# A change to a kernel

A Trainium2 kernel in raw Bass. Each change is traced through the code before it is run; then its result is given, and at the end why.

## The inputs

From the reference program:

~~~python
D_MODEL = 1024
BATCH = 1
SEQ = 256
DEPTH = 2
CHUNK = 64
Q_BLOCK = 128
MLA_HEADS = 8
MLA_NOPE = 64
MLA_ROPE = 32
MLA_V = 64
Q_LORA = 384
KV_LORA = 256
ROPE_THETA = 10000.0
SB_HEADS = 8
SB_DIM = 64
C_HEADS = 16
C_DIM = 64
LEFT_CHUNKS = 8
BAND = (LEFT_CHUNKS + 1) * CHUNK
REL_CLIP = 256
D_FF = -(-8 * D_MODEL // (3 * 256)) * 256
EVEN_IN = Q_LORA + KV_LORA + MLA_ROPE + 3 * SB_HEADS * SB_DIM
MIX_EVEN = MLA_HEADS * MLA_V + SB_HEADS * SB_DIM
MIX_ODD = C_HEADS * C_DIM
N_EVEN = (DEPTH + 1) // 2
N_ODD = DEPTH // 2
RMS_EPS = 1e-6
DEPTH_2 = 1
HEAD_DIM = 64
W_BR = D_MODEL // 2
N_BRANCH = 3
H_A = W_BR // HEAD_DIM
MOBA_BLOCK = 256
MOBA_TOPK = 3
MOBA_QCHUNK = 32
DIL_PAIRS = ((128, 1), (512, 4), (2048, 16))
N_DIL = len(DIL_PAIRS)
H_B = W_BR // HEAD_DIM
DIL_QCHUNK = 64
H_C = W_BR // HEAD_DIM
KV_C = 2
SWA_WINDOW = 128
N_BUCKETS = 32
REL_MAX_DIST = 2048
H_TOT = H_A + N_DIL * H_B + H_C
OFF_A = 0
OFF_B = H_A
OFF_C = H_A + N_DIL * H_B
EPS = 1e-6
def setup_inputs(seed=0):
    out = dict(first_inputs(seed))
    for name, value in second_inputs(seed + 1).items():
        if name != "x":
            out[name + "_2"] = value
    return out
def setup_inputs(seed=0):
    import zlib
    import numpy as np
    out = dict(_drawn_inputs(seed))
    spreads = {}
    factors = {'ev_g_cq': 8.0,
     'ev_g_ckv': 6.355,
     'od_rel_bias': 4.66,
     'ln_g_2': 8.0,
     'qk_g_2': 8.0,
     'sinks_2': 189.834,
     'rel_bias_2': 2.863}
    for name, (base, spread) in spreads.items():
        noise = np.random.default_rng([zlib.crc32(name.encode()), seed]).standard_normal(out[name].shape)
        drawn = base * np.exp(spread * noise) if base else spread * noise
        out[name] = __import__('jax').numpy.asarray(drawn.astype(out[name].dtype))
    for name, factor in factors.items():
        out[name] = (out[name] * factor).astype(out[name].dtype)
    return out
~~~

## The kernel

This version passes the check below. Parts that the changes do not touch are left out, as marked.

~~~python
import math
from contextlib import ExitStack
import numpy as np
import concourse.bass as bass
from concourse import mybir
P = 128
TB = 2
S = TB * P
D = 1024
KT = D // P
FF = 2816
FT = 256
# ... lines 13 to 15 left out
HD = 64
# ... lines 17 to 30 left out
class Ordinals:
    def __init__(self):
# ... lines 33 to 35 left out
        self.pair = 0
        self.turn = 0
# ... lines 38 to 43 left out
def build_program(nc, x, w_in0, w_uq, w_ukv, w_out0, w_qkv, rel_band, w_out1, w_gate, w_up, w_down, g_final,
# ... lines 45 to 48 left out
    class_rows = nc.dram_tensor("class_rows", [16, S - 1], f32, kind="Internal").ap()
    scale_rows = nc.dram_tensor("scale_rows", [S], f32, kind="Internal").ap()
    stat_rows = [nc.dram_tensor(f"stat_rows{i}", [S, 16], f32, kind="Internal").ap() for i in range(2)]
    ctx = ExitStack()
    with ctx:
        def sb(name, shape, dt=f32):
            return ctx.enter_context(nc.sbuf_tensor(name, shape, dt))
        def sem(name):
            return ctx.enter_context(nc.semaphore(name))
        h = sb("h", [P, TB, D])
        uT_hi = sb("uT_hi", [P, KT, S], f32r)
        uT_lo = sb("uT_lo", [P, KT, S], f32r)
        oT_hi = sb("oT_hi", [P, KT, S], f32r)
        oT_lo = sb("oT_lo", [P, KT, S], f32r)
# ... lines 63 to 65 left out
        bias = sb("bias", [P, 4, 8, S])
# ... lines 67 to 70 left out
        heads = sb("heads", [P, TB, 40, HD])
# ... lines 72 to 74 left out
        m_chunk = sb("m_chunk", [P, S])
# ... lines 76 to 91 left out
        flat_bias = bias[:, :, :, :].rearrange("p a b c -> p (a b c)")
        flat_heads = heads[:, :, :, :].rearrange("p a b c -> p (a b c)")
# ... lines 94 to 103 left out
        keeps = [flat_bias[:, 768 * i:768 * i + 768].rearrange("p (j c) -> p j c", j=2) for i in range(2)]
        sticks = [flat_bias[:, 768 * i:768 * i + 768].rearrange("p (j c) -> p j c", j=2) for i in (2, 3)]
        kT_mla = flat_bias[:, 4352:6400].rearrange("p (t c) -> p t c", t=4)
        k_rot = flat_bias[:, 6400:6464].rearrange("p (b c) -> p b c", b=TB)
        cq = flat_bias[:, 6528:7296].rearrange("p (b c) -> p b c", b=TB)
        ckv = flat_bias[:, 7296:7808].rearrange("p (b c) -> p b c", b=TB)
        q_mla = flat_heads[:, 0:1536].rearrange("p (b n c) -> p b n c", b=TB, c=MLA_QK)
        k_mla = flat_heads[:, 1536:3072].rearrange("p (b n c) -> p b n c", b=TB, c=MLA_QK)
        v_mla = flat_heads[:, 3072:4096].rearrange("p (b c) -> p b c", b=TB)
        window_kvs = flat_bias[:, 5632:6144].rearrange("p (b c) -> p b c", b=TB)
        swish = flat_bias[:, 2048:5120].rearrange("p (i b c) -> p i b c", i=3, b=TB)
        branch_out = flat_logit[:, 0:1024].rearrange("p (b c) -> p b c", b=TB)
        rot_t = flat_heads[:, 4096:4608].rearrange("p (b n c) -> p b n c", b=TB, c=32)
        m_strict = flat_heads[:, 4608:4864]
        head_outs = heads[:, 0:TB, 32:36, :].rearrange("p t n d -> p t (n d)")
        window_outs = flat_bias[:, 5120:5120 + 2 * S].rearrange("p (t c) -> p t c", t=2)
        ones = flat_heads[:, 4864:5120]
        onehot = flat_heads[0:32, 1792:1792 + REL]
        rel_f = flat_heads[0:40, 0:REL]
        dist_m = flat_heads[0:40, 384:384 + REL]
        thin = flat_heads[0:40, 1024:1024 + P]
        acc = [ctx.enter_context(nc.psum_tensor(f"acc{i}", [P, 512], f32)) for i in range(4)]
        pair_ps = ctx.enter_context(nc.psum_tensor("pair_ps", [P, 2, 512], f32))
        turn_ps = ctx.enter_context(nc.psum_tensor("turn_ps", [P, 2, 512], f32))
        qkT_ps, out_ps = acc[2], acc[3][:, :]
        turn_banks = [turn_ps[:, 0, :], turn_ps[:, 1, :]]
        pair_banks = [pair_ps[:, 0, :], pair_ps[:, 1, :]]
        acc_banks = [acc[0][:, :], acc[1][:, :]]
        stream_banks = {norm: pair_banks + ([acc[0][:, :], acc[2][:, :]] if norm in (FFN0, FFN1) else turn_banks)
# ... lines 133 to 135 left out
        side_banks = [acc[2][:, :], acc[3][:, :]]
# ... lines 137 to 141 left out
        def branch_banks(i, half):
            return acc[2:4] if (i, half) != (0, 0) else acc[0:2]
        groups = ("last", "classes")
# ... lines 145 to 148 left out
        def out_bank(kind, t):
            if kind in groups:
                return acc[3][:, S * (t % 2):S * (t % 2) + S]
            if kind in ("sb", "band"):
                return two_outs(t - t % 2)[:, S * (t % 2):S * (t % 2) + S]
            return pair_banks[t % 2] if kind == "mla" else out_ps
        def two_outs(t):
            return acc[3][:, :] if t < 4 else pair_banks[t // 2 - 2]
# ... lines 157 to 201 left out
        out_read = sem("out_read")
        out_copied = sem("out_copied")
# ... lines 204 to 226 left out
        def block_cols(kind, blk):
            return slice(P * blk, P * blk + P) if kind == "classes" else key_cols(blk)[0]
        def prob_width(kind):
            return 256 if kind == "classes" else 384
# ... lines 231 to 236 left out
        def back(cols):
            return slice(S - cols.stop, S - cols.start)
        block = ctx.enter_context(nc.Block())
        @block.sync
        def _(sp):
# ... lines 242 to 244 left out
            def load(parts):
                since(sp, lo_done, n.unit - (RING - 1))
                for dst, src in parts:
                    sp.dma_start(dst, src).then_inc(raw_full[n.slot], 32 // len(parts))
# ... lines 249 to 265 left out
            def down_unit(layer, c):
                src = w_down[layer][bass.ds(c * FT, FT), :].rearrange("(k p) c -> p k c", p=P)
                load([(view(2, D), src)])
# ... lines 269 to 320 left out
            for c0 in (6656, 7936):
                chunk_units(w_in2, KT, slice(c0, c0 + 512), 512)
            for i in range(3):
                for half in range(2):
                    c0 = 8448 + D * i + 512 * half
# ... lines 326 to 334 left out
        def _(pool):
# ... lines 336 to 338 left out
            for dst, src in ((onehot[:, :], bucket_onehot), (dist_m, dist_mask)):
                pool.dma_start(dst, src).then_inc(tables, 16)
            pool.wait_ge(raw_full[1], 32)
            for dst, src in ((m_strict[:, :], strict_mask),
                             (m_chunk[:, :], chunk_mask), (cs[:, :, :, :], rope),
                             (sink[:, :], sinks.partition_broadcast(P))):
                pool.dma_start(dst, src).then_inc(consts, 16)
# ... lines 346 to 349 left out
            pool.dma_start(class_rows[:, P - 1:S - 1], thin[16:32, :]).then_inc(rel_stored, 16)
# ... lines 351 to 365 left out
            for g in range(2, 4):
                pool.wait_ge(unit_used, FFN_UNITS[1] + 2 + 7 * g)
                pool.dma_start(bias[:, g, :, 0:P], bass.AP(class_rows.tensor, 8 * (g - 2) * (S - 1),
                                                           [[1, P], [S - 1, 8], [1, P]])).then_inc(bias_full[g], 16)
# ... lines 370 to 387 left out
        def _(pe):
# ... lines 389 to 414 left out
            def chunk_unit(x_hi, x_lo, kts, width, first, last, between=None, banks=acc[0:2], reads=0):
                pe.wait_ge(lo_done, n.unit + 1)
                parts = unit_parts(len(kts), width)
                for blk in range(TB):
                    if between:
                        between(blk)
                    if first and reads is not None:
                        since(pe, acc_read, (n.chunk - reads) * 2 + (blk - 1))
                    done = half_unit(banks[blk][:, 0:width], x_hi, x_lo, kts, parts, blk, first, last)
                    if blk == 0 and last:
# ... lines 425 to 427 left out
                if last:
                    n.chunk = n.chunk + 1
            def unit_in_halves(kt0, between=None):
                count = kt0 // 4 + 1
                for k0, ready in ((0, first_lo), (2, lo_done)):
# ... lines 433 to 436 left out
                    for blk in range(TB):
                        last = kt0 + k0 == 6
                        done = half_unit(acc[blk][:, :], uT_hi, uT_lo, range(kt0 + k0, kt0 + k0 + 2), parts, blk,
                                         kt0 + k0 == 0, last)
                        if last and blk == 0:
# ... lines 442 to 444 left out
            def chunk(x_hi, x_lo, nkt, width, x_kt=0, banks=acc[0:2], reads=0):
# ... lines 446 to 449 left out
            def proj_half(kts, blk, first, last, ahead=0):
# ... lines 451 to 454 left out
                for k, kt in enumerate(kts):
                    xh, xl = oT_hi[:, kt, tokens(blk)], oT_lo[:, kt, tokens(blk)]
                    for i, (xp, wp) in enumerate(((xh, wh), (xh, wl), (xl, wh))):
                        for half in range(2):
                            done = mm(acc[2 * blk + half][:, :], xp, wp[:, k, 512 * half:512 * half + 512],
                                      start=first and k == 0 and i == 0, stop=last and k == 1 and i == 2)
                if blk == 0 and last:
# ... lines 462 to 465 left out
            def proj_unit(kts, first, last):
                for blk in range(TB):
                    proj_half(kts, blk, first, last)
            def turn(tile, nkt, banks):
                for k in range(nkt):
                    for blk in range(TB):
                        c0 = (k % 2) * S + blk * P
                        done = transpose(banks[k // 2][:, c0:c0 + P], tile(k, blk), ident[:, :])
# ... lines 474 to 476 left out
            def turn_part(norm, blk, part):
                for kt in range(4 * part, 4 * part + 4):
                    c0 = (kt % 2) * S + blk * P
                    done = transpose(stream_banks[norm][kt // 2][:, c0:c0 + P], h[:, blk, P * kt:P * kt + P], ident[:, :])
                    if blk == 1 and kt % 2:
                        done.then_inc(turned, 1)
            def keep_busy(times):
                for _ in range(times):
                    mm(acc[3][:, 0:P], ones[:, 0:P], ones[:, 0:P], start=True, stop=True)
# ... lines 486 to 496 left out
            def closing_unit(kt0, ahead=0, norm=None):
# ... lines 498 to 500 left out
                def piece(blk, half):
                    for k, kt in enumerate((kt0, kt0 + 1)):
                        xh, xl = oT_hi[:, kt, tokens(blk)], oT_lo[:, kt, tokens(blk)]
                        for j, (xp, wp) in enumerate(((xh, wh), (xh, wl), (xl, wh))):
                            done = mm(acc[2 * blk + half][:, :], xp, wp[:, k, 512 * half:512 * half + 512],
# ... lines 506 to 531 left out
            def turn_tokens(t, bank):
                for i in range(4):
                    src = qkv[:, i // 2, i % 2, P * (t % 4):P * (t % 4) + P]
                    done = transpose(bank[:, P * i:P * i + P], src, ident[:, :])
                done.then_inc(qkT_done, 1)
                n.turn = n.turn + 1
            def turn_heads(tile, t, bank):
# ... lines 539 to 541 left out
                n.turn = n.turn + 1
            def logits(kind, t, pair0, turn0):
                if kind in groups:
                    if t < 2:
                        pe.wait_ge(qkT_read, turn0 + (2, 4)[t])
# ... lines 547 to 549 left out
                else:
                    pe.wait_ge(qkT_read, turn0 + (t + 1))
# ... lines 552 to 559 left out
                for j in range(2):
                    if kind == "mla":
                        q, k = [tile[0:MLA_QK, t, S * j:S * j + S] for tile in (qkT, kT_mla)]
                    else:
                        q, k = [qkT[HD * j:HD * j + HD, t % 4, S * i:S * i + S] for i in range(2)]
                    mm(logit_tile(kind, t)[:, j, 0:128], q[:, 0:128], k[:, 0:128], start=True, stop=True)
                    if kind == "classes":
# ... lines 567 to 587 left out
            def value_columns(t, blk, c0):
                if n.window:
                    c0 = P + HD * (t % 4 // 2)
                    return window_kvs[:, blk, c0:c0 + HD]
                return qkv[:, 2, blk, c0:c0 + HD]
            def values(kind, t, pair0):
# ... lines 594 to 602 left out
                for blk in range(TB):
                    for j in range(2):
                        c0 = P * (t % 4) + HD * j
                        v = v_mla[:, blk, c0:c0 + HD] if kind == "mla" else value_columns(t, blk, c0)
                        if kind == "classes":
# ... lines 608 to 610 left out
                        done = mm(bank[HD * j:HD * j + HD, P * blk:S], v,
                                  prT[:, t % 2, j, S * blk:S * blk + S - P * blk],
                                  start=blk == 0, stop=blk == 1, skip_group_check=True)
                done.then_inc(out_done, 1)
            def turn_outputs(half, pair0, outs):
                pe.wait_ge(out_copied, pair0 + 2 * (half + 1) - 16)
                pe.wait_ge(out_read, pair0 + 2 * half)
                for t in range(2):
                    for blk in range(TB):
                        done = transpose(acc[2][:, S * t + P * blk:S * t + P * blk + P], outs[:, t, P * blk:P * blk + P],
                                         ident[:, :])
                done.then_inc(out_turned, 2)
            def two_logits(kind, t, pair0, turn0):
                for i in range(2):
                    logits(kind, t + i, pair0, turn0)
            def two_values(kind, t, pair0):
                for i in range(2):
                    values(kind, t + i, pair0)
            def first_group():
                chunk(uT_hi, uT_lo, KT, 512)
                chunk(uT_hi, uT_lo, KT, 512, banks=acc[2:4], reads=None)
                chunk(uT_hi, uT_lo, KT, 512, reads=1)
            def project(widths, middle, end, classes=False):
                n.classes = classes
# ... lines 635 to 641 left out
                        end(s)
                        s += 1
                n.classes = False
            def first_turns(qk):
# ... lines 646 to 667 stand in the diff
                        two_logits(kind, 2, pair0, turn0)
                        pe.wait_ge(acc_read, copied)
                        two_values(kind, 0, pair0)
                    if s == 3:
# ... lines 672 to 677 stand in the diff
                n.pair = pair0 + 4
            def project_last_and_attend(kind, copied):
                pair0, turn0 = n.pair, n.turn - 2
                def middle(s):
                    if s == 0:
                        for t in range(2, 4):
                            turn_tokens(t, qk_banks[t])
                    if s == 2:
                        turn_probs(kind, 1, pair0)
# ... lines 687 to 692 stand in the diff
                        two_logits(kind, 2, pair0, turn0)
                        pe.wait_ge(acc_read, copied)
                        two_values(kind, 0, pair0)
                    if s == 3:
# ... lines 697 to 714 stand in the diff
                        two_logits(kind, 2, pair0, turn0)
                        pe.wait_ge(acc_read, copied)
# ... lines 717 to 723 stand in the diff
                def end(s):
                    if s == 0:
                        pe.wait_ge(qk_ready, qk)
                        pe.wait_ge(keys_spread, 1)
                        for t in range(4):
                            turn_tokens(t, qk_banks[t])
                    if s == 2:
# ... lines 731 to 736 stand in the diff
                n.pair = pair0 + 4
            def halves(x_hi, x_lo, kts, width, first, last, between):
                def run(blk):
                    for step in between[blk]:
                        step()
                chunk_unit(x_hi, x_lo, kts, width, first, last, run)
# ... lines 743 to 745 left out
            def output_piece(kt0, i, blk, halves=(0, 1), first=False, last=False):
# ... lines 747 to 750 left out
                for k, kt in enumerate((kt0, kt0 + 1)):
                    xh, xl = oT_hi[:, kt, tokens(blk)], oT_lo[:, kt, tokens(blk)]
                    for j, (xp, wp) in enumerate(((xh, wh), (xh, wl), (xl, wh))):
                        for half in halves:
                            done = mm(acc[2 * blk + half][:, :], xp, wp[:, k, 512 * half:512 * half + 512],
                                      start=first and k == 0 and j == 0, stop=last and k == 1 and j == 2)
                return done
            def band_mixer():
                pair0, turn0, copied = n.pair, n.turn, 2 * n.chunk
                def turned(t, after):
                    def run():
                        pe.wait_ge(acc_read, copied + after)
                        since(pe, qkT_read, turn0 + t)
                        turn_tokens(t, qkT_ps[:, :])
                    return run
                def logs(t):
                    return lambda: logits("band", t, pair0, turn0)
                def probs(t):
                    return lambda: turn_probs("band", t, pair0)
                def vals(t):
                    def run():
                        pe.wait_ge(acc_read, copied + (6 if t < 4 else 12))
# ... lines 773 to 783 left out
                pe.wait_ge(qkT_read, turn0 + 8)
                pe.wait_ge(lo_done, n.unit + 1)
                output_piece(0, 0, 1, first=True)
# ... lines 787 to 791 left out
                output_piece(0, 0, 0, first=True).then_inc(unit_used, 1)
# ... lines 793 to 800 left out
                n.pair = pair0 + 8
                pe.wait_ge(out_read, n.pair)
                closing_unit(6, 3, FFN1)
            def first_mixer():
                def distances():
                    pe.wait_ge(tables, 32)
                    pe.wait_ge(gains_full, 32)
                    mm(acc[2][0:40, 0:REL], tabT[:, :], onehot[:, :], start=True, stop=True).then_inc(tab_done, 1)
                def stick_turns(t0, copied):
                    def run():
                        pe.wait_ge(acc_read, copied)
# ... lines 812 to 827 left out
                def turn_cq():
                    pe.wait_ge(acc_read, 4)
                    pe.wait_ge(qkT_read, 2)
                    turn(lambda k, blk: cq[:, blk, P * k:P * k + P], 3, side_banks)
                def turn_ckv():
                    pe.wait_ge(acc_read, 8)
                    pe.wait_ge(qkT_read, 3)
                    turn(lambda k, blk: ckv[:, blk, P * k:P * k + P], 2, side_banks)
# ... lines 836 to 851 left out
                def out_piece(i, blk, halves=(0, 1), first=False, last=False):
                    return output_piece(order[i], i, blk, halves, first, last)
# ... lines 854 to 874 left out
                out_piece(0, 1, first=True)
# ... lines 876 to 878 left out
                out_piece(0, 0, first=True).then_inc(unit_used, 1)
# ... lines 880 to 902 left out
                n.pair = 8
                pe.wait_ge(out_read, 8)
                closing_unit(2, 3, FFN0)
            def swiglu(norm):
# ... lines 907 to 918 left out
                def turn_hidden(c):
                    pe.wait_ge(u_ready, n0 + c + 1)
                    since(pe, turned_lo, b0 + c)
                    turn(lambda k, blk: hid[:, blk, P * k:P * k + P], 2, turn_banks)
                def down(c, first, last):
                    pe.wait_ge(turned_lo, b0 + c + 1)
                    proj_unit((0, 1), first, last)
                def step(c, first):
# ... lines 927 to 929 left out
                    down(c - 1, first, False)
                def last_step(c):
# ... lines 932 to 937 left out
                    for k in range(2):
# ... lines 939 to 941 left out
                        for xp, wp in ((xh, wh), (xh, wl), (xl, wh)):
                            for half in range(2):
                                done = mm(acc[2 + half][:, :], xp, wp[:, k, 512 * half:512 * half + 512],
# ... lines 945 to 959 left out
            turn_input()
            first_mixer()
            swiglu(MIX1)
# ... lines 963 to 971 stand in the diff
                pe.wait_ge(u_ready, n.written)
                o = heads[:, :, HEAD0[i]:HEAD0[i] + 8, :].rearrange("p b n d -> p b (n d)")
                turn(lambda k, blk: o[:, blk, P * k:P * k + P], 4, banks)
            def turn_full():
                pe.wait_ge(logit_read, n.pair + 4)
                turn_branch(0, pair_banks)
            n.window = True
            gates_and_attend("last", 11, 60, turn_full)
            def merged_tile(kt0):
                return lambda k, blk: merged[:, blk, P * (kt0 + k):P * (kt0 + k) + P]
            for i in range(3):
                if i:
                    turn_branch(i, turn_banks)
                for half in range(2):
# ... lines 986 to 988 left out
                    if step == 1:
                        pe.wait_ge(out_read, n.pair)
                    pe.wait_ge(turned_lo, n.bank)
                    if i == 2 and half == 1:
                        pe.wait_ge(gated, 5)
                        turn(merged_tile(0), 4, turn_banks)
# ... lines 995 to 1002 left out
            turn(merged_tile(4), 4, pair_banks)
# ... lines 1004 to 1008 left out
        def _(act):
            n = Ordinals()
            n.classes = False
# ... lines 1012 to 1016 left out
            act.add_instruction(mybir.InstLoadActFuncSet(
                name=nc.get_next_instruction_name(), engine=mybir.EngineType.Activation,
                act_func_set_id=LN_EXP_TABLES, ins=[], outs=[]))
# ... lines 1020 to 1030 left out
            def slot_step(width=UNIT, ahead_exists=True):
                if ahead_exists:
                    round_unit(2, width)
                next_slot()
# ... lines 1035 to 1041 left out
            def split_banks(dst, kt0, nkt, banks, norm=None):
                for k0 in range(0, nkt, 2):
                    m = min(2, nkt - k0)
                    act.wait_ge(turned, n.bank + 1)
                    if norm is None:
                        done = activation(dst[:, kt0 + k0:kt0 + k0 + m, :].rearrange("p k t -> p (k t)"),
                                          banks[k0 // 2][:, 0:m * S], ACT.Copy)
                    else:
                        for k in range(k0, k0 + m):
                            c = GAIN_COL[norm] + k + (kt0 if norm not in (CQ, CKV) else 0)
                            done = activation(dst[:, kt0 + k, :], banks[k0 // 2][:, (k - k0) * S:(k - k0 + 1) * S],
# ... lines 1053 to 1080 left out
            def scale_of(blk, sign=1):
                if n.classes:
# ... lines 1083 to 1085 left out
            def copy_block(blk, copies):
# ... lines 1087 to 1090 left out
                for i, (dst, src, func, scale) in enumerate(copies):
                    done = activation(dst, src, func, scale=scale)
# ... lines 1093 to 1099 left out
            def plain(dst, width=512, banks=acc[0:2]):
                return lambda blk: [(dst(blk), banks[blk][:, 0:width], ACT.Copy, scale_of(blk))]
            def copy_pair(t):
                bank = qk_banks[t]
                act.wait_ge(qkT_done, n.turn + 1)
                activation(qkT[:, t, 0:S], bank[:, 0:S], ACT.Copy, scale=g_now[:, 0:1])
                activation(qkT[:, t, S:2 * S], bank[:, S:2 * S], ACT.Copy,
                           scale=g_now[:, 1:2]).then_inc(qkT_read, 1)
                n.turn = n.turn + 1
# ... lines 1109 to 1125 left out
            def copy_probs(t, pair0, kind):
                act.wait_ge(prT_done, pair0 + (t + 1))
                width = prob_width(kind)
                activation(prT[:, t % 2, 0, 0:width], prob_tile(kind, t)[:, 0, 0:width], ACT.Copy).then_inc(prT_act, 1)
            def round_outputs(kind, t, pair0, kt0):
                act.wait_ge(out_done, pair0 + (t + 1))
                activation(oT_hi[:, kt0 + t, :], out_bank(kind, t)[:, 0:S], ACT.Copy).then_inc(out_hi, 1)
# ... lines 1133 to 1136 left out
            def project(chunks, early=0):
                s = 0
                later = None
                for done in chunks:
                    for _ in range(2):
                        if s >= early:
                            slot_step()
                        if later:
                            later()
                        later = None
                        s += 1
                    later = done()
            def copy_outputs(kind, half, pair0, outs):
                act.wait_ge(out_done, pair0 + 2 * (half + 1))
                dst, src = outs, acc[3][:, :].rearrange("p (t c) -> p t c", t=2)
                if kind == "classes":
                    dst, src = outs.rearrange("p t (i c) -> p t c i", c=TB), acc[3][:, :].rearrange("p (t c i) -> p t c i", t=2, c=TB)
                activation(dst, src, ACT.Copy).then_inc(out_copied, 2)
            def group_gains(gains):
                link(activation(g_now[:, :], g_col[:, gains:gains + 2], ACT.Copy))
            def project_and_attend(chunks, kind, head0, gains, classes):
# ... lines 1158 to 1167 stand in the diff
                def second():
                    exponentiate(kind, 1, pair0, head0)
                    copy_probs(0, pair0, kind)
                later = chunks[0](second)
                slot_step()
                later()
                copy_probs(1, pair0, kind)
                slot_step()
                exponentiate(kind, 2, pair0, head0)
                def fourth():
                    exponentiate(kind, 3, pair0, head0)
                    copy_outputs(kind, 0, pair0, head_outs)
                    copy_probs(2, pair0, kind)
                later = chunks[1](fourth)
                slot_step()
                later()
                copy_probs(3, pair0, kind)
                copy_outputs(kind, 1, pair0, head_outs)
                slot_step()
                chunks[2]()
                n.classes = False
                n.pair = pair0 + 4
            def project_last_and_attend(chunks, kind, head0, gains):
                pair0 = n.pair
                group_gains(gains)
                for t in range(2):
                    copy_pair(t)
                slot_step()
                for t in range(2, 4):
                    copy_pair(t)
# ... lines 1198 to 1202 left out
                later = chunks[0](second)
                slot_step(1024)
                later()
# ... lines 1206 to 1208 left out
                def fourth():
                    exponentiate(kind, 3, pair0, head0)
                    copy_outputs(kind, 0, pair0, head_outs)
                later = chunks[1](fourth)
# ... lines 1213 to 1215 left out
                later()
                def third_values():
                    copy_outputs(kind, 1, pair0, head_outs)
                next_slot()
                later = chunks[2](third_values)
                later()
                round_unit(1)
                n.pair = pair0 + 4
            def gates_and_attend(chunks, kind, head0, gains, after_gates, branch_turned):
                pair0 = n.pair
                group_gains(gains)
                slot_step()
                for t in range(4):
# ... lines 1229 to 1250 stand in the diff
                chunks[2]()
                n.pair = pair0 + 4
            def copy_part(blk, copies):
                copy_block(blk, copies)
                if blk == 1:
                    n.chunk = n.chunk + 1
            def heads_copy(half):
                def run(blk):
                    dst = qkv[:, 0:2, blk, 256 * half:256 * half + 256]
                    copy_part(blk, [(dst, acc[blk][:, :].rearrange("p (i c) -> p i c", i=2), ACT.Copy,
                                     scale_of(blk))])
                return run
            def v_copy(blk):
                copy_part(blk, [(qkv[:, 2, blk, :], acc[blk][:, :], ACT.Copy, scale_of(blk))])
            def turned_copy(dst, bank):
                act.wait_ge(qkT_done, n.turn + 1)
                activation(dst, bank[0:dst.shape[0], :], ACT.Copy).then_inc(qkT_read, 1)
                n.turn = n.turn + 1
            def band_mixer():
                pair0 = n.pair
# ... lines 1271 to 1276 left out
                def outs(t):
# ... lines 1278 to 1305 left out
                outs(0)
# ... lines 1307 to 1317 left out
                outs(2)
# ... lines 1319 to 1331 left out
                outs(4)
# ... lines 1333 to 1336 left out
                outs(6)
                n.pair = pair0 + 8
                slot_step()
            def first_mixer():
                def cq_copy(blk):
                    copy_part(blk, [(cq[:, blk, :], acc[blk][:, 0:384], ACT.Copy, scale_of(blk))])
                def ckv_copy(blk):
                    copy_part(blk, [(ckv[:, blk, :], acc[blk][:, 0:256], ACT.Copy, scale_of(blk)),
                                    (k_rot[:, blk, :], acc[blk][:, 256:288], ACT.Copy, scale_of(blk))])
                def uq_copy(i):
                    def run(blk):
                        copy_part(blk, [(q_mla[:, blk, 4 * i:4 * i + 4, :].rearrange("p n c -> p (n c)"),
                                         acc[blk][:, 0:384], ACT.Copy, scale_of(blk))])
                    return run
                def ukv_copy(i):
                    def run(blk):
                        src = acc[blk][:, :].rearrange("p (n c) -> p n c", c=128)
                        copy_part(blk, [(k_mla[:, blk, 4 * i:4 * i + 4, 0:HD], src[:, :, 0:HD], ACT.Copy, scale_of(blk)),
                                        (v_mla[:, blk, 256 * i:256 * i + 256].rearrange("p (n c) -> p n c", c=HD),
                                         src[:, :, HD:128], ACT.Copy, scale_of(blk))])
# ... lines 1357 to 1449 left out
                n.pair = 8
                slot_step()
            def copy_qkv(i, banks=acc[0:2]):
# ... lines 1453 to 1489 left out
            def swiglu():
                n0, b0 = n.written, n.bank
                def gate(c):
                    act.wait_ge(unit_used, n.unit)
                    since(act, u_ready, n0 + c)
                    step_ps = turn_ps if isinstance(c, int) and c == 0 else pair_ps
                    activation(hid_e[:, 0, :], step_ps[:, 0, 0:FT], ACT.Exp, scale=scale_of(0, -1))
                    link(activation(hid_e[:, 1, :], step_ps[:, 1, 0:FT], ACT.Exp, scale=scale_of(1, -1)))
                    link(activation(hid_e, hid_e, ACT.Ln, bias=1.0))
                    activation(hid_e, hid_e, ACT.Exp, scale=-1.0).then_inc(gate_exp, 1)
# ... lines 1500 to 1572 left out
            u0, c0, p0, t0, local0, base0 = n.unit, n.chunk, n.pair, n.turn, n.raw_local, n.raw_base
# ... lines 1574 to 1609 left out
            gates_and_attend([swish_gate(1), swish_gate(2), lambda: gate_exponentials(0)], "last", 32, 8, factors(0, 1, 4),
# ... lines 1611 to 1632 left out
        def _(dve):
# ... lines 1634 to 1646 left out
            def slot_step(width=UNIT, ahead_exists=True):
                if ahead_exists:
                    split_unit(2, width)
                n.next_unit()
            def split_banks(hi, lo, kt0, nkt, banks, norm=None):
                for k0 in range(0, nkt, 2):
                    m = min(2, nkt - k0)
                    dve.wait_ge(turned_hi, n.bank + 1)
                    if norm is None:
                        a, b = [t[:, kt0 + k0:kt0 + k0 + m, :].rearrange("p k t -> p (k t)") for t in (lo, hi)]
                        done = v.tensor_tensor(a, banks[k0 // 2][:, 0:m * S], b.bitcast(f32), ALU.subtract)
                    else:
                        for k in range(k0, k0 + m):
                            c = GAIN_COL[norm] + k + (kt0 if norm not in (CQ, CKV) else 0)
                            done = v.scalar_tensor_tensor(
                                lo[:, kt0 + k, :], banks[k0 // 2][:, (k - k0) * S:(k - k0 + 1) * S],
# ... lines 1663 to 1689 left out
            def add_quarter(i, unit=0):
# ... lines 1691 to 1697 left out
                v.tensor_tensor(h[:, blk, c], acc[2 * blk + half][:, :], h[:, blk, c], ALU.add).then_inc(h_ready, 1)
# ... lines 1699 to 1710 left out
            def maxima(kind, t, pair0, head0, bias_of):
# ... lines 1712 to 1714 left out
                if kind == "classes":
                    class_maxima(t, pr[:, :, 0:S].rearrange("p j (b c) -> p j b c", b=TB), pair0, bias_of)
# ... lines 1717 to 1729 left out
            def class_maxima(t, pr, pair0, bias_of):
                for blk in range(TB):
                    cols = block_cols("classes", blk)
                    done = v.scalar_tensor_tensor(pr[:, :, blk, ::-1],
                                                  logit_tile("classes", t)[:, :, cols][:, :, ::-1], HD ** -0.5,
# ... lines 1735 to 1761 left out
            def copy_probs(t, pair0, kind):
                dve.wait_ge(prT_done, pair0 + (t + 1))
                width = prob_width(kind)
                v.tensor_copy(prT[:, t % 2, 1, 0:width], prob_tile(kind, t)[:, 1, 0:width]).then_inc(prT_dve, 1)
# ... lines 1766 to 1773 left out
            def outputs(kind, t, pair0, kt0):
                dve.wait_ge(out_hi, pair0 + (t + 1))
                v.tensor_tensor(oT_lo[:, kt0 + t, :], out_bank(kind, t)[:, 0:S],
# ... lines 1777 to 1781 left out
            def token_outputs(half, pair0, head0):
                dve.wait_ge(out_turned, pair0 + 2 * (half + 1) - 16)
                h0 = head0 + 4 * half
                v.tensor_scalar_mul(heads[:, :, h0:h0 + 4, :].rearrange("p b (t n) d -> p b t (n d)", t=2),
                                    acc[2][:, :].rearrange("p (t b c) -> p b t c", t=2, b=TB), 1.0).then_inc(out_read, 2)
# ... lines 1787 to 1794 left out
            def band_mixer():
                pair0 = n.pair
# ... lines 1797 to 1804 left out
                def outs(t):
                    two_outputs("band", t, pair0, 0)
                for _ in range(4):
                    slot_step()
                dve.wait_ge(band_ready, 1)
                tops(0)
                tops(1)
# ... lines 1812 to 1819 stand in the diff
                slot_step()
                probs(1)
                norm(3)
                slot_step()
                outs(0)
# ... lines 1825 to 1831 left out
                outs(2)
                slot_step()
                norm(5)
                probs(4)
                slot_step()
                tops(6)
# ... lines 1838 to 1847 stand in the diff
                outs(6)
                n.pair = pair0 + 8
            def project(done, after_unit={}, early=0):
                for s in range(6):
# ... lines 1852 to 1855 left out
                    if s in done:
                        done[s]()
            def project_and_attend(kind, head0, bias_of, sums, norms_of):
                pair0 = n.pair
# ... lines 1860 to 1865 stand in the diff
                copy_probs(1, pair0, kind)
                slot_step()
                maxima(kind, 2, pair0, head0, bias_of)
                maxima(kind, 3, pair0, head0, bias_of)
                slot_step()
                norms_of(0)()
                copy_probs(2, pair0, kind)
                copy_probs(3, pair0, kind)
                sums()
                slot_step()
                token_outputs(0, pair0, head0)
# ... lines 1877 to 1889 stand in the diff
                copy_probs(1, pair0, kind)
                slot_step(1024)
                maxima(kind, 2, pair0, head0, bias_of)
                maxima(kind, 3, pair0, head0, bias_of)
                slot_step(1024)
                norms_of(0)()
# ... lines 1896 to 1932 stand in the diff
                n.squares = n.squares + 1
                dve.wait_ge(squared, n.squares)
                n.sums = n.sums + 1
                v.tensor_reduce(stat[:, 0, :], square[:, :, :].rearrange("p b (n d) -> p (b n) d", d=HD),
                                op=ALU.add, axis=AX.X).then_inc(summed, 1)
            def head_norm(i):
                def run():
# ... lines 1940 to 1944 left out
                    n.qk = n.qk + 1
                    dve.wait_ge(qk_ready, n.qk)
                return run
            n.sums, n.qk = 0, 0
# ... lines 1949 to 1954 left out
            def first_mixer():
# ... lines 1956 to 1971 left out
                v.tensor_tensor(rel_f, acc[2][0:40, 0:REL], dist_m, ALU.add).then_inc(rel_ready, 1)
# ... lines 1973 to 2033 left out
                n.pair = 8
                n.qk = 1
            def swiglu(norm):
                n0, b0, e0 = n.handed, n.bank, n.exps
                def gate(c):
                    dve.wait_ge(gate_exp, e0 + c + 1)
                    step_ps = turn_ps if isinstance(c, int) and c == 0 else pair_ps
                    gate_ps, up_ps = step_ps[:, :, 0:FT], step_ps[:, :, FT:2 * FT]
                    for blk in range(TB):
                        done = v.scalar_tensor_tensor(hid_g[:, blk, :], gate_ps[:, blk, :],
                                                      norms[:, norm, 7, blk:blk + 1], hid_e[:, blk, :],
                                                      ALU.mult, ALU.mult)
                    link(done)
                    since(dve, turned, b0 + c)
                    v.tensor_tensor(hid, up_ps, hid_g, ALU.mult).then_inc(u_ready, 1)
# ... lines 2049 to 2052 left out
                def step(c):
# ... lines 2054 to 2056 left out
                    gate(c)
# ... lines 2058 to 2060 left out
                gate(0)
# ... lines 2062 to 2071 left out
                gate(NF - 1)
# ... lines 2073 to 2119 left out
            for g in range(3):
                project_and_attend(("last", "last", "classes")[g], g * 8, class_table(g) if g == 2 else table(g),
# ... lines 2122 to 2127 left out
            def window_keys():
# ... lines 2129 to 2137 left out
                def spread(group, r0, count):
                    c0 = HD * (4 * group + r0)
# ... lines 2140 to 2261 left out
def gain_columns(g_mix, g_ffn, g_ln2, g_cq, g_ckv, qk_g, g_final):
    heads = np.concatenate([qk_g, qk_g], 1)
    rows = [g.reshape(-1, P) for g in (g_mix, g_ffn, g_ln2, g_cq, g_ckv, heads, g_final)]
    return np.ascontiguousarray(np.concatenate(rows, 0).T)
def kernel(**inputs):
# ... lines 2267 to 2270 left out
    first = {"w_in0": "ev_w_in", "w_uq": "ev_w_uq", "w_ukv": "ev_w_ukv",
# ... lines 2272 to 2289 left out
~~~

## The check

Each version is built for the chip and then run in the instruction-level simulator with its race detector on. The run must end, and the outputs must be finite and agree with the reference within bounds. A version can fail by a data race, a semaphore race, a deadlock, NaN or inf, wrong values, a read of memory that it has not written, or a refusal by the build. The simulator fills memory that was never written with NaN and refuses most reads of bytes that still belong to an earlier tile.

## Change 1, to the kernel above

~~~diff
--- before.py
+++ after.py
@@ -646,22 +646,23 @@
                 pe.wait_ge(qk_ready, qk)
                 for t in range(2):
                     turn_tokens(t, qk_banks[t])
-            def project_and_attend(kind, copied, following=None, classes=False):
-                pair0, turn0 = n.pair, n.turn - 2
+            def project_and_attend(kind, copied, following, qk=None, classes=False):
+                pair0, turn0 = n.pair, n.turn - (0 if qk else 2)
                 def middle(s):
                     if s == 0:
+                        if qk:
+                            first_turns(qk)
                         for t in range(2, 4):
                             turn_tokens(t, qk_banks[t])
                     if s == 2:
                         turn_probs(kind, 1, pair0)
                     if s == 4:
                         turn_probs(kind, 3, pair0)
-                        turn_outputs(0, pair0, head_outs)
-                    if s == 5:
-                        turn_outputs(1, pair0, head_outs)
                 def end(s):
                     if s == 0:
                         two_logits(kind, 0, pair0, turn0)
+                        if not qk:
+                            turn_outputs(1, pair0 - 4, head_outs)
                     if s == 1:
                         turn_probs(kind, 0, pair0)
                     if s == 2:
@@ -672,6 +673,7 @@
                         turn_probs(kind, 2, pair0)
                     if s == 4:
                         two_values(kind, 2, pair0)
+                        turn_outputs(0, pair0, head_outs)
                     if s == 5:
                         first_turns(following)
                 project((512, 512, 512), middle, end, classes)
@@ -687,6 +689,7 @@
                 def end(s):
                     if s == 0:
                         two_logits(kind, 0, pair0, turn0)
+                        turn_outputs(1, pair0 - 4, head_outs)
                     if s == 1:
                         turn_probs(kind, 0, pair0)
                     if s == 2:
@@ -697,18 +700,17 @@
                         turn_probs(kind, 2, pair0)
                     if s == 4:
                         turn_probs(kind, 3, pair0)
-                        turn_outputs(0, pair0, head_outs)
                     if s == 5:
                         two_values(kind, 2, pair0)
+                        turn_outputs(0, pair0, head_outs)
                 project((512, 512, 256), middle, end)
                 n.pair = pair0 + 4
             def gates_and_attend(kind, qk, copied, closing):
                 pair0, turn0 = n.pair, n.turn
                 def middle(s):
-                    if s == 0:
-                        turn_outputs(1, pair0 - 4, head_outs)
                     if s == 1:
                         two_logits(kind, 0, pair0, turn0)
+                        turn_outputs(1, pair0 - 4, head_outs)
                     if s == 2:
                         turn_probs(kind, 0, pair0)
                     if s == 3:
@@ -717,7 +719,6 @@
                         two_values(kind, 0, pair0)
                     if s == 4:
                         turn_probs(kind, 2, pair0)
-                        turn_outputs(0, pair0, window_outs)
                     if s == 5:
                         two_values(kind, 2, pair0)
                         closing()
@@ -731,6 +732,7 @@
                         turn_probs(kind, 1, pair0)
                     if s == 4:
                         turn_probs(kind, 3, pair0)
+                        turn_outputs(0, pair0, window_outs)
                     if s == 5:
                         turn_outputs(1, pair0, window_outs)
                 project((512, 512, 512), middle, end)
@@ -963,9 +965,8 @@
             band_mixer()
             swiglu(LN2)
             first_group()
-            first_turns(3)
             for g in range(3):
-                project_and_attend(("last", "last", "classes")[g], g * 6 + 36, g * 2 + 5, classes=g > 0)
+                project_and_attend(("last", "last", "classes")[g], g * 6 + 36, g * 2 + 5, (3, None, None)[g], classes=g > 0)
             project_last_and_attend("classes", 54)
             def turn_branch(i, banks):
                 n.written += 1
@@ -1158,10 +1159,9 @@
                 pair0 = n.pair
                 n.classes = classes
                 group_gains(gains)
-                for t in range(2):
-                    copy_pair(t)
-                slot_step()
-                for t in range(2, 4):
+                for t in range(4):
+                    if t == (0 if head0 == 0 else 2):
+                        slot_step()
                     copy_pair(t)
                 slot_step()
                 exponentiate(kind, 0, pair0, head0)
@@ -1229,22 +1229,22 @@
                     copy_pair(t)
                 slot_step()
                 later = chunks[0](lambda: exponentiate(kind, 0, pair0, head0))
-                later()
                 exponentiate(kind, 1, pair0, head0)
                 copy_probs(0, pair0, kind)
+                later()
                 copy_probs(1, pair0, kind)
                 slot_step()
                 slot_step()
                 def third():
                     exponentiate(kind, 2, pair0, head0)
-                    copy_outputs(kind, 0, pair0, window_outs)
                     exponentiate(kind, 3, pair0, head0)
                 later = chunks[1](third)
+                copy_outputs(kind, 0, pair0, window_outs)
                 later()
+                copy_probs(2, pair0, kind)
+                slot_step()
+                copy_probs(3, pair0, kind)
                 after_gates()
-                copy_probs(2, pair0, kind)
-                slot_step()
-                copy_probs(3, pair0, kind)
                 slot_step()
                 copy_outputs(kind, 1, pair0, window_outs)
                 branch_turned()
@@ -1812,8 +1812,8 @@
                 norm(0)
                 slot_step()
                 norm(1)
-                slot_step()
                 probs(0)
+                slot_step()
                 tops(2)
                 tops(3)
                 norm(2)
@@ -1838,10 +1838,10 @@
                 tops(7)
                 probs(5)
                 norm(6)
-                slot_step()
                 norm(7)
                 outs(4)
                 probs(6)
+                slot_step()
                 slot_step()
                 probs(7)
                 slot_step()
@@ -1860,6 +1860,8 @@
                 slot_step()
                 maxima(kind, 0, pair0, head0, bias_of)
                 maxima(kind, 1, pair0, head0, bias_of)
+                if head0:
+                    token_outputs(1, pair0 - 4, head0 - 8)
                 slot_step()
                 copy_probs(0, pair0, kind)
                 sums()
@@ -1877,13 +1879,13 @@
                 norms_of(1)()
                 slot_step()
                 keep_sums(head0)
-                token_outputs(1, pair0, head0)
                 n.pair = pair0 + 4
             def project_last_and_attend(kind, head0, bias_of, sums, norms_of, gate, keys):
                 pair0 = n.pair
                 slot_step()
                 maxima(kind, 0, pair0, head0, bias_of)
                 maxima(kind, 1, pair0, head0, bias_of)
+                token_outputs(1, pair0 - 4, head0 - 8)
                 slot_step()
                 copy_probs(0, pair0, kind)
                 sums()
@@ -1896,37 +1898,37 @@
                 copy_probs(2, pair0, kind)
                 copy_probs(3, pair0, kind)
                 slot_step()
-                token_outputs(0, pair0, head0)
                 gate()
                 keep_sums(head0)
                 keys()
+                token_outputs(0, pair0, head0)
                 slot_step()
                 n.pair = pair0 + 4
             def gates_and_attend(kind, head0, bias_of, full, gate, first, weights, turned_split):
                 pair0 = n.pair
-                token_outputs(1, pair0 - 4, 24)
                 slot_step()
                 full()
-                slot_step()
                 maxima(kind, 0, pair0, head0, bias_of)
                 maxima(kind, 1, pair0, head0, bias_of)
-                gate(1)
+                token_outputs(1, pair0 - 4, 24)
+                slot_step()
                 copy_probs(0, pair0, kind)
                 copy_probs(1, pair0, kind)
-                slot_step()
-                first()
-                slot_step()
+                gate(1)
                 maxima(kind, 2, pair0, head0, bias_of)
                 maxima(kind, 3, pair0, head0, bias_of)
+                slot_step()
+                slot_step()
+                copy_probs(2, pair0, kind)
+                first()
                 gate(2)
-                copy_probs(2, pair0, kind)
-                slot_step()
                 copy_probs(3, pair0, kind)
+                slot_step()
                 token_outputs(0, pair0, head0)
                 weights()
-                slot_step()
                 turned_split()
                 keep_sums(head0)
+                slot_step()
                 token_outputs(1, pair0, head0)
                 n.pair = pair0 + 4
             def head_sums():
~~~

### Trace

1. Hunks in order.
- PE `project_and_attend`: gains `qk`. `first_turns(qk)` moves into `middle(0)` for g=0. `turn_outputs(1, pair0 - 4, ...)` moves to the next group's `end(0)`. `turn_outputs(0)` moves from `middle(4)` to `end(4)`, after `two_values(kind, 2)`. These touch acc[2], acc[3], `head_outs`, `out_copied`, `out_read`, `out_turned`.
- PE `project_last_and_attend`: the previous group's half 1 goes to `end(0)`, and half 0 goes to `end(5)` after `two_values(kind, 2)`.
- PE `gates_and_attend`: half 1 of the last group goes after `two_logits` in `middle(1)`, and window half 0 goes from `middle(4)` to `end(4)`.
- PE top level: `first_turns(3)` is dropped and the call passes `(3, None, None)[g]`.
- ACT `project_and_attend`: the `slot_step` sits before t=0 when `head0 == 0`, otherwise before t=2.
- ACT `gates_and_attend`: `later`, `copy_outputs(0)`, the probability copies and `after_gates` are reordered.
- DVE `band_mixer`: two `slot_step` calls move around `probs(0)` and `probs(6)`.
- DVE group functions: `token_outputs(1, pair0 - 4, head0 - 8)` comes after the next maxima, and the gates order changes.

2. Arguments of the new call. For g=0: `copied=36`, `following=5`, `qk=3`, `classes=False`. For g=1: 42, 7, None, True. For g=2: 48, 9, None, True. With qk set, `turn0 = n.turn - 0` is taken before any turn of the group. Formerly two turns had been issued and 2 was subtracted, so the base is equal. `first_turns(following)` at s=5 precedes groups 1, 2 and the last one, where 2 is still subtracted. Ordinals agree.

3. ACT slot count at g=0. New order: `slot_step`, copies 0 to 3, `slot_step`. Old order: copies 0 and 1, `slot_step`, copies 2 and 3, `slot_step`. Both have two steps. For head0 = 8 and 16 the old order remains. On PE, `first_turns(3)` waits on `qk_ready`, whose DVE producer precedes DVE's group code. The bodies of `round_unit` and `project` are left out, so their finer waits cannot be read; the printed parts show no cycle.

4. Does the deferred half 1 deadlock? Take 16 as the first group's pair0: band and first mixer leave n.pair at 8 and then 16, and the `- 16` in the waits fits that. In group 1, pair0 = 20. PE `end(0)` calls `turn_outputs(1, 16)`: it waits `out_copied` >= 16 + 4 - 16 = 4 and `out_read` >= 18. ACT's two copies of group 0 give 2 + 2 = 4. DVE's `token_outputs(0, 16)` at the end of group 0 gives 18. DVE then runs maxima(0) and maxima(1), fed by `two_logits`, which PE issued before the turn, and waits `out_turned` >= 4. Half 0 gave 2 and this one gives 4. No cycle here.

5. Destination of the deferred token output in group 1: `head0 - 8 = 0`, h0 = 0 + 4 = 4, so heads 4 to 7 of group 0. In the last group head0 is 24, as the gates call's `24` shows, and 24 - 8 = 16 selects group 2. The gates call names group 24. All are the right heads.

6. acc[2] between halves. `turn_outputs` waits `out_read` >= pair0 + 2*half before writing, and DVE increments it by 2 on the read itself. Half 1 cannot overwrite half 0 unread. That use of acc[2] closes.

7. The staging buffer: does anything protect `head_outs` between halves? It is `heads[:, 0:TB, 32:36, :]` as [P, 2, 256]. `copy_outputs` has `dst, src = outs, ...` for either half, with `half` used only in the wait. So half 0 and half 1 write the same bytes. PE reads them in `turn_outputs` through `outs[:, t, P * blk:P * blk + P]`, four transposes.

8. Old order in group 0 (pair0 = 16): `middle(4)` issued `turn_outputs(0)`, then `end(4)` issued `two_values(kind, 2)`, whose `done.then_inc(out_done, 1)` brings `out_done` to 20. ACT's half 1 copy waits `out_done` >= 16 + 4 = 20. The Trainium skill's TensorE page says matmuls start and complete in program order, so 20 implied that the four half 0 transposes had finished reading. That edge protected the buffer.

9. New order: `end(4)` runs `two_values(kind, 2)` first, with `out_done` reaching 20 on its last matmul, then `turn_outputs(0, 16, head_outs)`. ACT, after `copy_probs(3)` (wait `prT_done` >= 20, incremented in `middle(4)`), runs `copy_outputs(kind, 1, ...)`. Its only wait is `out_done` >= 20. It may then write `head_outs` while the four transposes of half 0 are queued or reading it. Completion at 20 now says nothing about them.

10. Is there another edge from those transposes to that ACT write? They increment `out_turned`, waited on by DVE's `token_outputs`. In DVE's group the `token_outputs(0)` call comes after all its probability copies, and in ACT's order nothing between `copy_probs(3)` and `copy_outputs(1)` waits on anything. `later()` comes before both and finishes chunk 1, issued earlier on PE. The `slot_step` and `chunks[2]()` follow the write. `copy_outputs` is printed whole, and hidden waits inside `values` stand before the `out_done` increment, so they cannot order reads issued after it. The suspicion stands as an unordered write after read.

11. Data effect: if ACT wins, pairs 2 and 3 of the group replace pairs 0 and 1 in the transposes. The overlap depends on timing, but the missing order exists on every schedule.

12. `project_last_and_attend` repeats it: `end(5)` has `two_values(kind, 2)` and then `turn_outputs(0)`, while ACT's `third_values` copies half 1 on `out_done` alone. Its neighbours are partly left out.

13. Gates: `turn_outputs(0, pair0, window_outs)` is in `end(4)` and `two_values(kind, 2)` in `middle(5)`. The transposes still precede the increment for half 1, so `window_outs` is protected. ACT's `copy_outputs(0)` precedes `copy_probs(2)`, and PE waits for it through `out_copied` before turning.

14. acc[3] at the second `two_values`: ACT reads half 0 in `copy_outputs(0)` before `copy_probs(2)` inside `fourth`. The values presumably wait for those copies in left-out lines, so no verdict rests there. The DVE band moves keep their slot counts, and nothing printed breaks.

15. Weighing: the ordinals and deferred waits hold. The first fault met is in group 0: ACT's half 1 write of `head_outs` against PE's half 0 transposes, with no semaphore between them. It recurs in every later head group. Wrong values would be only a consequence of timing, and the race detector should report the pair first. The forecast is a data race.

Verdict before the run: it fails with a data race (chance of passing: 4 in 100).

### Result

The version failed with a data race.

~~~text
RaceCondition: Single-core race (core 0)
WRITE(heads) without proper synchronization with prior op READ(heads) which is PE instruction #3200, but this WRITE is only synchronized with PE instructions through #3199.
Prior Instruction I-3016 :  PE Matmult wait:S[out_read]>=16 out=[dt.float32@acc2_set:[[512, 128], [1, 128]]] in=[dt.float32@ident_set:[[128, 128], [1, 128]], dt.float32@heads_set+2048:[[5120, 128], [1, 128]]] start_tensor_calc=True stop_tensor_calc=True is_transpose=True tile_size=(128, 128) tile_position=(0, 0) 
Current Instruction I-5530 : ACT Activation out=[dt.float32@heads_set+2048:[[5120, 128], [2560, 2], [1, 256]]] in=[dt.float32@acc3_set:[[512, 128], [1, 512]], 0, 1, 0] func=ActivationFunctionType.Copy  update:S[out_copied]+=2
~~~

## Trying a fix

Step 9 found it: I-3016, PE #3200, waiting `out_read` >= 16, is group 0's first half 0 transpose; ACT I-5530, the half 1 copy, is ordered only through #3199, likely the last value matmul. `copy_outputs` needs half 0's `out_turned`, which also covers `project_last_and_attend`.

~~~diff
--- before.py
+++ after.py
@@ -1150,4 +1150,6 @@
             def copy_outputs(kind, half, pair0, outs):
                 act.wait_ge(out_done, pair0 + 2 * (half + 1))
+                if half:
+                    act.wait_ge(out_turned, pair0 + 2 * half - 16)
                 dst, src = outs, acc[3][:, :].rearrange("p (t c) -> p t c", t=2)
                 if kind == "classes":
~~~

Group 0's half 1 copy now waits `out_turned` >= 2, posted by the last half 0 transpose; later groups add 4 each. Behind the values that this copy already waits for through `out_done`, that turn waits only for ACT's earlier half 0 copy and DVE's earlier reads, so no cycle appears. Half 0 copies already follow the deferred half 1 turn through `out_done`. The remaining risk is a hidden fault in the reordered bank uses, whose waits are partly left out. Chance of passing: 75 in 100.

The patched version passed the check.

The pass confirms that the added wait on `out_turned` removes the reported race without a deadlock in the simulator; the patched version was not run on a chip. It cures the fault: the shared buffer is rewritten only after half 0's reads. Given up is the overlap of those transposes with ACT's half 1 copy. For `window_outs` the wait adds no order, and `project_last_and_attend` is mended by the same line. No run tested a hunk alone.

## Why change 1 failed

A semaphore increment orders a waiter after the instruction that posts it and after whatever is ordered before that instruction, not after work issued later on the same engine. By the Trainium skill's TensorE page matmuls complete in program order, so before the change `out_done` covered the half 0 transposes, issued ahead of the values; in the four head groups it now does not.

A chip could meet the fault: the skill's overview page calls unsynchronized access by independent engines a real hazard, and ACT could replace data before PE reads it (not run).

The trace in hindsight. The forecast was right. Steps 7 to 10 decided it and hold; the message names the pair of step 9, and its bound at #3199 bears out the missing edge of step 10. Step 12's second site, `project_last_and_attend`, is not in the message; the patched version puts the same wait before its half 1 copy, so its printed conflict is gone. Steps 3, 12 and 14 leaned on left-out lines, and step 14's "presumably" is a guess; the pass supports only that no fault showed there in the simulator. Step 13's closure holds, since `end(4)` precedes `middle(5)`. Three slips do not touch the verdict: step 3 calls the body of `project` left out, but ACT's is printed whole and PE's in part; step 4 reverses the mixers, since the first mixer sets `n.pair` to 8 and the band mixer brings it to 16; and step 5's "group 24" is the head base 24, not a group number.

To carry over. When a read is moved behind the instruction whose semaphore releases a writer on another engine, check whether that increment was also the only proof that the read had finished, above all where two halves share one staging buffer.
